# A change to a kernel

A Trainium2 kernel in raw Bass. Each change is traced through the code before it is run; then its result is given, and at the end why.

## The inputs

From the reference program:

~~~python
D_MODEL = 1024
BATCH = 1
SEQ = 512
DEPTH = 2
N_EVEN = (DEPTH + 1) // 2
N_ODD = DEPTH // 2
D_FF = 2816
RMS_EPS = 1e-6
ROPE_THETA = 10000.0
GLA_HEADS = 4
GLA_DK = 64
GLA_DV = 128
GLA_GATE_RANK = 16
GLA_GATE_TAU = 16.0
GLA_CHUNK = 64
POOL_WINDOWS = (2, 4, 8, 16)
POOL_GROUPS = 4
POOL_GROUP_DIM = 128
POOL_DIM = POOL_GROUPS * POOL_GROUP_DIM
ATT_HEADS = 8
ATT_KV_HEADS = 2
ATT_HEAD_DIM = 128
IDX_HEADS = 4
IDX_DIM = 64
TOPK_MAX = 256
Q_BLOCK = 128
EVEN_SIZES = (GLA_HEADS * GLA_DK, GLA_HEADS * GLA_DK, GLA_HEADS * GLA_DV, GLA_HEADS * GLA_DV, GLA_GATE_RANK, POOL_DIM)
EVEN_IN = sum(EVEN_SIZES)
EVEN_SPLITS = tuple(int(s) for s in np.cumsum(EVEN_SIZES)[:-1])
EVEN_MIX = GLA_HEADS * GLA_DV + POOL_DIM
ODD_SIZES = (ATT_HEADS * ATT_HEAD_DIM, ATT_KV_HEADS * ATT_HEAD_DIM, ATT_KV_HEADS * ATT_HEAD_DIM, IDX_HEADS * IDX_DIM, IDX_DIM, IDX_HEADS)
ODD_IN = sum(ODD_SIZES)
ODD_SPLITS = tuple(int(s) for s in np.cumsum(ODD_SIZES)[:-1])
CHUNK = 64
def setup_inputs(seed=0):
    out = dict(first_inputs(seed))
    for name, value in second_inputs(seed + 1).items():
        if name != "x":
            out[name + "_2"] = value
    return out
def setup_inputs(seed=0):
    import zlib
    import numpy as np
    out = dict(_drawn_inputs(seed))
    spreads = {}
    factors = {'ffn1_norm': 3.213,
     'ffn2_norm': 4.175,
     'gla_out_norm': 14.901,
     'pool_scale': 10.645,
     'final_norm': 2.782,
     'ada_b_2': 3.18,
     'a_norm_w_2': 3.113,
     'b_qn_w_2': 8.0,
     'b_kn_w_2': 8.0}
    for name, (base, spread) in spreads.items():
        noise = np.random.default_rng([zlib.crc32(name.encode()), seed]).standard_normal(out[name].shape)
        drawn = base * np.exp(spread * noise) if base else spread * noise
        out[name] = __import__('jax').numpy.asarray(drawn.astype(out[name].dtype))
    for name, factor in factors.items():
        out[name] = (out[name] * factor).astype(out[name].dtype)
    return out
~~~

## The kernel

This version passes the check below. Parts that the changes do not touch are left out, as marked.

~~~python
from contextlib import ExitStack
import concourse.bass as bass
from concourse import mybir
ALU = mybir.AluOpType
ACT = mybir.ActivationFunctionType
AX = mybir.AxisListType
F32 = mybir.dt.float32
F32R = mybir.dt.float32r
I32 = mybir.dt.int32
P = 128
T = 512
D = 1024
KT = D // P
TT = T // P
# ... lines 15 to 24 left out
GLA_CH = T // GLA_CHUNK
# ... lines 26 to 28 left out
GDN_QK, GDN_HEADS, GDN_DH, CONV = 8, 16, 128, 4
GDN_QW, GDN_VW = GDN_QK * GDN_DH, GDN_HEADS * GDN_DH
GDN_Z, GDN_B = 2 * GDN_QW + GDN_VW, 2 * GDN_QW + 2 * GDN_VW
FOX_HEADS, FOX_DH = 16, 64
INV_BLOCK = 16
INV_PART = 64
RAW, SPLIT, BANKS = 4, 4, 4
# ... lines 36 to 55 left out
        first = BASE[f"ffn{f}"][0] + AHEAD
        n += max(0, min(b - first, 4 * ADA_TURNS))
    return n
def raw_of(b):
    return b + ada_loads_before(b)
# ... lines 61 to 63 left out
class Steps:
    def __init__(self, sem, names, lead=0):
        self.sem, self.names, self.n, self.lead = sem, list(names), len(names), lead
        self.at = {name: k + 1 + lead for k, name in enumerate(self.names)}
        assert len(self.at) == self.n
        self.next = 0
    def done(self, name):
        assert self.names[self.next % self.n] == name, (name, self.names[self.next % self.n])
        self.next += 1
        return self.sem, 1
    def after(self, name, turn=0):
        return self.sem, turn * self.n + self.at[name]
    def turns_before(self, turn):
        return self.sem, turn * self.n + self.lead
def col(i, n=1, step=T):
    return bass.ds(i * step, n * step)
def first_and_second_block(nc, a, out):
    with ExitStack() as ctx:
        def sem(name):
            return ctx.enter_context(nc.semaphore(name))
        cursor = [16512]
        def sb(name, cols, dt=F32, parts=P):
            at = cursor[0]
            cursor[0] += -(-cols * 4 // 32) * 32
            return nc.alloc_sbuf_tensor_at(name, [parts, cols], dt, offset=at)
        hres = sb("hres", KT * T)
        x_hi, x_lo = sb("x_hi", KT * T, F32R), sb("x_lo", KT * T, F32R)
        w_raw = [sb(f"w_raw{s}", D) for s in range(RAW)]
        w_hi = [sb(f"w_hi{s}", D, F32R) for s in range(SPLIT)]
        w_lo = [sb(f"w_lo{s}", D, F32R) for s in range(SPLIT)]
        sumsq, rstd = sb("sumsq", T), sb("rstd", T)
        arena = cursor[0]
        cursor[0] += 48 * T * 4
        def tile(name, k, n=1, dt=F32):
            assert k + n <= 48
            return nc.alloc_sbuf_tensor_at(name, [P, n * T], dt, offset=arena + k * T * 4)
# ... lines 100 to 106 stand in the diff
        sumsq_w = rstd
        ada_lo = sumsq
        ident_r, ones_r, causal_r = sb("ident_r", P, F32R), sb("ones_r", P, F32R), sb("causal_r", P, F32R)
        fox_pick = sb("fox_pick", FOX_HEADS)
        eye16, own_block = sb("eye16", INV_BLOCK), sb("own_block", INV_PART // INV_BLOCK)
        ident, ones, ones64 = sb("ident", P), sb("ones", P), sb("ones64", P)
# ... lines 113 to 117 left out
        gate_w = sb("gate_w", 256, parts=16)
# ... lines 119 to 124 left out
        eps_c, half_pi, nfox_b, dt_b, neg_a, eps2_c, eps_q = (small[:, k:k + 1] for k in range(7))
        std4, rs4 = (small[:, 56 + 8 * k:64 + 8 * k] for k in range(2))
# ... lines 127 to 134 left out
        bank = [ctx.enter_context(nc.psum_tensor(f"bank{k}", [P, T], F32)) for k in range(8)]
        w_loaded = [sem(f"w_loaded{s}") for s in range(RAW)]
        part_loaded = sem("part_loaded")
        w_hi_done = sem("w_hi_done")
        w_lo_done = sem("w_lo_done")
        block_done = sem("block_done")
# ... lines 141 to 145 left out
        eps_made, cond_made = sem("eps_made"), sem("cond_made")
        squared, sum_added = sem("squared"), sem("sum_added")
        squared_w, sum_added_w, sw_made, sw_squared = sem("squared_w"), sem("sum_added_w"), sem("sw_made"), sem("sw_squared")
# ... lines 149 to 154 stand in the diff
        ada_made, ada_added, ada_summed = sem("ada_made"), sem("ada_added"), sem("ada_summed")
        normed = sem("normed")
        mod_done = sem("mod_done")
# ... lines 158 to 160 left out
        block = ctx.enter_context(nc.Block())
        pe_, act_, dve_, pool_, sp_ = nc.tensor, nc.scalar, nc.vector, nc.gpsimd, nc.sync
        def load_raw(sp, raw, src, i=0, n=0, cols=(0, P), kts=KT):
            sp.wait_ge(w_lo_done, raw + 1 + i * n)
            dst = w_raw[raw % RAW].rearrange("p (k c) -> p k c", c=P)[:, 0:kts, cols[0]:cols[1]]
            sp.dma_start(dst, src).then_inc(w_loaded[raw % RAW], 16)
        def load(sp, b, src, i=0, n=0, cols=(0, P), kts=KT):
            load_raw(sp, raw_of(b), src, i, n, cols, kts)
        def load_parts(sp, b, before, parts):
            raw = raw_of(b)
            sp.wait_ge(w_lo_done, raw + 1)
            for k, (src, (c0, c1)) in enumerate(parts):
# ... lines 173 to 176 left out
                else:
                    sp.dma_start(dst, src).then_inc(w_loaded[raw % RAW], 16)
        def loaded(raw, i=0, n=0):
            return w_loaded[raw % RAW], 16 * (raw // RAW + 1) + i * (16 * n // RAW)
        def split_hi(act, b, i=0, n=0, raws=None):
            raw = raw_of(b)
            act.wait_ge(*loaded(raw, i, n if raws is None else raws))
            act.wait_ge(block_done, b + 1 + i * n)
            act.activation(w_hi[b % SPLIT][:], w_raw[raw % RAW][:], ACT.Copy).then_inc(w_hi_done, 1)
        def split_lo(dve, b, i=0, n=0):
# ... lines 187 to 193 stand in the diff
            for kk, kt in enumerate(kts):
                if part is not None and kk // (KT // parts) != part:
# ... lines 196 to 201 stand in the diff
                mm.then_inc(block_done, 1)
        def x_of(buf):
            return lambda kt: buf[:, kt * T:kt * T + T]
        def weight_cols(w, i, k0=0, k1=KT):
            return w.rearrange("(k p) n -> p k n", p=P)[:, k0:k1, i]
        def in_turns(eng, count, body):
            turns = count // 4
            if turns > 1:
                with eng.Fori(0, turns) as i:
# ... lines 211 to 220 left out
        def project_pe(pe, run, b0, t0, count, r=None, begun=0):
# ... lines 222 to 230 left out
            for u in range(begun, min(count, 4)):
                if u == begun and r is not None:
                    one(u, 0, 0, 0)
                    spread_pe(pe, r)
# ... lines 235 to 237 left out
            if count > 4:
                with pe.Fori(1, count // 4) as i:
                    for u in range(4):
                        one(u, i, 4)
                for u in range(count // 4 * 4, count):
# ... lines 243 to 253 stand in the diff
                dve.wait_ge(block_done, SPLIT + b0 + u + 1 + i * n)
                take(u + i * n, bank[(t0 + u) % BANKS][:]).then_inc(tile_free, 1)
            in_turns(dve, count, one)
        def cuts(kts):
            return [range(k, min(k + KT, kts)) for k in range(0, kts, KT)]
        def down_sp(sp, w, b0, kts):
            parts = cuts(kts)
            with sp.Fori(0, KT // 4) as i:
                for q in range(4):
                    for m, ks in enumerate(parts):
                        load(sp, b0 + q * len(parts) + m, weight_cols(w, bass.ds(i * (4 * P) + q * P, P), ks[0], ks[-1] + 1),
                             i, 4 * len(parts), kts=len(ks))
# ... lines 266 to 273 left out
        def down_pe(pe, b0, t0, kts, hi, lo, h_sem, h_count):
            parts = cuts(kts)
            with pe.Fori(0, KT // 4) as i:
                for q in range(4):
                    pe.wait_ge(tile_free, t0 + q + 1 + i * 4)
                    for m, ks in enumerate(parts):
                        if q == 0:
                            pe.wait_ge(h_sem, h_count - (kts - 1 - ks[-1]))
                        products(pe, b0 + q * len(parts) + m, bank[(t0 + q) % BANKS][:], x_of(hi), x_of(lo), ks,
                                 m == 0, m == len(parts) - 1, i, 4 * len(parts))
        def down_dve(dve, b0, t0, kts, scale, after=None):
            n = len(cuts(kts))
            for q in range(KT):
# ... lines 287 to 290 left out
                dve.wait_ge(block_done, SPLIT + b0 + q * n + n)
                r = hres[:, q * T:q * T + T]
                s = scale if isinstance(scale, float) else scale[:, q:q + 1]
                dve.scalar_tensor_tensor(r, bank[(t0 + q) % BANKS][:], s, r, ALU.mult, ALU.add).then_inc(tile_free, 1)
# ... lines 295 to 301 stand in the diff
                    act.wait_ge(sw_made, 1)
                if r:
# ... lines 304 to 310 stand in the diff
            act.activation((sq[k % 2] if k else sumsq)[:], x, ACT.Square).then_inc(squared, 1)
            if r == W_NORM:
                act.activation((sq_w[k % 2] if k else sumsq_w)[:], x, ACT.Square, scale=sw[:, k:k + 1]).then_inc(squared_w, 1)
# ... lines 314 to 323 stand in the diff
                    if k > 1:
# ... lines 325 to 380 stand in the diff
            act.activation(x_hi[:, x], hres[:, x], ACT.Copy, scale=gain[:, k:k + 1]).then_inc(x_hi_done, 1)
        def fold_act(act, gain, r, ready, count0):
            def after(k):
                fold_hi(act, gain, k, ready, count0)
                square_act(act, r, k, ready, count0)
            return after
        def fold_dve(dve, gain, run, ready, count0):
            def after(k):
                dve.wait_ge(ready, count0 + k)
                dve.wait_ge(x_hi_done, KT * run + k + 1)
                x = slice(k * T, k * T + T)
                dve.scalar_tensor_tensor(x_lo[:, x], hres[:, x], gain[:, k:k + 1], x_hi[:, x].bitcast(F32),
                                         ALU.mult, ALU.subtract).then_inc(x_ready, 1)
            return after
        def weights_act(act):
            act.wait_ge(sw_squared, 1)
            act.activation(sw[:], sw[:], ACT.Sqrt, bias=eps_c).then_inc(sw_made, 1)
        def folded_act(act, r):
            std_act(act, r)
            act.wait_ge(rstd_in_bank, r + 1)
            act.activation(rstd[:], bank[4][:], ACT.Copy).then_inc(rstd_done, 1)
        def folded_dve(dve, r):
# ... lines 403 to 414 stand in the diff
                hi = x_hi[:, k * T:k * T + T].bitcast(F32)
                dve.scalar_tensor_tensor(x_lo[:, k * T:k * T + T], xn[k % 2][:], shift[:, k:k + 1], hi,
                                         ALU.add, ALU.subtract).then_inc(x_ready, 1)
            for k in range(KT):
                if k >= 2:
                    low(k - 2)
                    dve.wait_ge(x_ready, KT * run + k - 1)
                dve.scalar_tensor_tensor(xn[k % 2][:], hres[:, k * T:k * T + T], gain[:, k:k + 1], bank[4][:],
                                         ALU.mult, ALU.mult).then_inc(xn_done, 1)
            low(KT - 2)
            low(KT - 1)
        def final_norm_dve(dve):
            dve.wait_ge(final_in_bank, 1)
            for k in range(KT):
                x = hres[:, k * T:k * T + T]
                dve.scalar_tensor_tensor(x, x, par[:, R_FINAL + k:R_FINAL + k + 1], bank[7][:], ALU.mult, ALU.mult).then_inc(normed, 1)
# ... lines 431 to 500 left out
        def ffn_pe(pe, f, run, r, begun=0):
# ... lines 502 to 546 left out
        def ffn_dve(dve, f, r, after, first=None):
# ... lines 548 to 581 left out
        class Gla:
# ... lines 583 to 595 left out
            e_mid, e_end, e_all, end = ([gla_cols[:, (2 * k + m) * GLA_CH:(2 * k + m + 1) * GLA_CH] for m in range(2)] for k in range(4))
# ... lines 597 to 631 left out
        def gla_pe(pe, run, r):
# ... lines 633 to 733 left out
            def part(q, kts, first, last):
# ... lines 735 to 756 left out
        def gla_act(act, r, after):
# ... lines 758 to 828 left out
            def high(h):
                act.wait_ge(*G.dve.after(f"og{h}" if h < 4 else f"pw{h - 4}"))
                act.activation(h_hi[:, h * T:h * T + T], G.out(h)[:], ACT.Copy).then_inc(*s.done(f"hi{h}"))
# ... lines 832 to 837 left out
        def gla_dve(dve, r, after):
            G, s = Gla, Gla.dve
            def taken(n):
                u = GLA_BLOCKS.index(n)
                split_lo(dve, G.b0 + u + AHEAD)
                dve.wait_ge(block_done, SPLIT + G.b0 + u + 1)
                out = G.a_lr if n == "a" else {"q": G.q, "k": G.k, "v": G.v, "g": G.g, "u": G.u}[n[0]][int(n[1])]
                dve.tensor_tensor(out[:], gla_bank(n)[:], rstd[:], ALU.mult).then_inc(tile_free, 1)
# ... lines 846 to 893 left out
            def normed(h):
                dve.wait_ge(*G.act.after(f"rs{h}"))
                dve.tensor_tensor(G.o_n[h][:], G.o_n[h][:], G.o_rs[h][:], ALU.mult).then_inc(*s.done(f"on{h}"))
# ... lines 897 to 922 left out
            def low(h):
                dve.wait_ge(*G.act.after(f"hi{h}"))
                x = slice(h * T, h * T + T)
                dve.tensor_tensor(h_lo[:, x], G.out(h)[:], h_hi[:, x].bitcast(F32), ALU.subtract).then_inc(*s.done(f"lo{h}"))
# ... lines 927 to 970 left out
        class Dsa:
# ... lines 972 to 975 left out
            bias = [tile(f"dsa_bias{t}", 16 + t, dt=F32R) for t in range(TT)]
# ... lines 977 to 979 left out
            part = [tile(f"dsa_part{m}", (47, 46)[m]) for m in range(2)]
# ... lines 981 to 1130 left out
        def dsa_act(act, r, after):
# ... lines 1132 to 1177 left out
            def high(n):
                t, _, g, _ = dsa_unit(n * DSA_GROUP)
                act.wait_ge(*H.pe.after(f"pv{n * DSA_GROUP + DSA_GROUP - 1}"))
                act.activation(by_heads(h_hi, t, g), heads3(dsa_out(n)), ACT.Copy).then_inc(*H.act.done(f"hi{n}"))
# ... lines 1182 to 1195 left out
        def dsa_dve(dve, r, after):
# ... lines 1197 to 1210 left out
            def taken(u, dst):
                split_lo(dve, S.b0 + u + AHEAD)
                dve.wait_ge(block_done, SPLIT + S.b0 + u + 1)
                dve.tensor_tensor(dst[:], bank[(S.t0 + u) % BANKS][:], rstd[:], ALU.mult).then_inc(tile_free, 1)
# ... lines 1215 to 1284 left out
            def low(n):
                t, _, g, _ = dsa_unit(n * DSA_GROUP)
                dve.wait_ge(*H.act.after(f"hi{n}"))
                dve.tensor_tensor(by_heads(h_lo, t, g), heads3(dsa_out(n)), by_heads(h_hi, t, g).bitcast(F32), ALU.subtract).then_inc(*H.dve.done(f"lo{n}"))
# ... lines 1289 to 1327 left out
        class Gdn:
            b0, t0 = BASE["gdn"]
            o_hi, o_lo = ([tile(f"gdn_o_{n}{h}", k + h, dt=F32R) for h in range(2)] for n, k in (("hi", 0), ("lo", 2)))
            gb, dec, eg_row = ([tile(f"gdn_{n}{h}", k + h) for h in range(2)] for n, k in (("gb", 4), ("dec", 6), ("eg_row", 8)))
            sq, dn_off = ([tile(f"gdn_{n}{h}", k + h) for h in range(2)] for n, k in (("sq", 10), ("dn_off", 12)))
# ... lines 1333 to 1337 left out
            zs = [tile(f"gdn_zs{h}", 18 + h) for h in range(2)]
            v_tok, kdec, qdec, attnT, E, Pw, W1, W2, W3, W5 = (
# ... lines 1340 to 1347 left out
            rows_saved, gb_loaded, out_done, halves_begun = (sem(f"gdn_{n}") for n in ("rows_saved", "gb_loaded", "out_done", "halves_begun"))
            prep_pe = Steps(sem("gdn_prep_pe"), ["turn", "last"])
            prep_act = Steps(sem("gdn_prep_act"), ["beta", "x", "ax", "ex", "ln", "ea", "eg", "egl", "kd"])
            prep_dve = Steps(sem("gdn_prep_dve"), ["sp", "g", "cum", "last_row", "beta", "gt", "diff", "neg_eg", "negb", "pick"])
            prep_pool = Steps(sem("gdn_prep_pool"), ["gates", "ones", "reset", "zero"])
        class GdnAt:
            def __init__(self, kind, m=0):
                self.kind, self.m = kind, m
                names = {"front": "q k v0 v1", "first": "q k v0 v1 z0 z1", "mid": "q k v0 v1 Oa Ob z0 z1", "last": "z0 z1 Oa Ob", "end": "Oa Ob"}[kind].split()
                self.b = Gdn.b0 + {"front": 1, "first": 5, "mid": 11 + 8 * m, "last": 59, "end": 63}[kind]
                self.t = Gdn.t0 + {"front": 1, "first": 5, "mid": 11 + 14 * m, "last": 95, "end": 105}[kind]
                self.block = {n: self.b + k for k, n in enumerate(names)}
                outs = [x for n in names for x in ([f"O{q}" for q in range(KT)] if n == "Oa" else [] if n == "Ob" else [n])]
                self.tile = {n: self.t + k for k, n in enumerate(outs)}
            def bank(self, n):
                return bank[self.tile[n] % BANKS]
            def free(self, n, i):
                return tile_free, self.tile[n] + 1 + i * 28
            def taken(self, n, i):
                return tile_free, BANKS + self.tile[n] + 1 + i * 28
            def through(self, n, i):
                return block_done, SPLIT + self.block[n] + 1 + i * 16
# ... lines 1370 to 1377 left out
        GDN_SPLITS = {"first": {"start": "q", "vc": "k", "f": "v0", "f2": "v1", "at": "z0", "end": "z1"},
                      "mid": {"start": "q", "vc": "k", "f": "v0", "f2": "v1", "at": "Oa", "vn3": "Ob", "end": "z0 z1"},
                      "last": {"start": "z0", "f": "z1", "f2": "Oa", "vn3": "Ob"}}
        GDN_STEPS = INV_BLOCK - 1
        GDN_EARLY = ("q", "k", "v0")
        class GdnNext:
            pe = Steps(sem("gdn_next_pe"), ["sum_q", "sum_k"])
            act = Steps(sem("gdn_next_act"), ["cw0", "cw1", "cs0", "cw2", "cs1", "sq_q", "sq_k", "cw3", "ss_q", "ss_k", "cs2", "cs3",
                                              "ln_q", "ln_k", "rs_q", "rs_k", "eg_0", "eg_1", "dec_0", "dec_1"])
            dve = Steps(sem("gdn_next_dve"), [f"c{n}{u}" for u in range(4) for n in "ab"])
            pool = Steps(sem("gdn_next_pool"), both(["da", "db"]) + ["n_k", "n_q"] + both(["dn", "in", "off"]))
# ... lines 1389 to 1394 stand in the diff
                       + [n for t in range(TT) for n in (both([f"ks{t}"]) if t else []) + both([f"vn{t}"])
                          + [f"{n}{t}_{h}" for h in range(2) for n in (["o", "ds"] if t < TT - 1 else ["o"])]]
                       + both(["sum"]))
            act = Steps(sem("gdn_act"), ["kc", "vc_0", "vc_1", "fa", "fb", "c", "f2a", "y", "bt", "ct"]
                        + [n for t in range(TT) for n in both([f"vn{t}"])] + both(["sq", "oc"]))
            dve = Steps(sem("gdn_dve"), both(["m", "in", "E", "at"]) + [f"{n}{k}" for k in range(GDN_STEPS) for n in ("ta", "tb")]
                        + ["P", "PT", "ga", "gb", "ha", "hb", "f2b", "va", "vb", "at"]
                        + [n for t in range(TT) for n in (both([f"r{t}"]) if t else []) + (both([f"s{t}"]) if t < TT - 1 else [])])
            pool = Steps(sem("gdn_pool"), both(["qd"]) + ["eye"] + both(["kd"]))
        def gdn_turns(eng, body):
            body(0, None, 0, GdnAt("first"))
# ... lines 1406 to 1414 left out
        def first(h):
            return bank[(4, 7)[h]]
# ... lines 1417 to 1465 left out
        def gdn_pe(pe, run):
# ... lines 1467 to 1492 left out
            def out_tile(at, i, p, q):
                pe.wait_ge(*at.free(f"O{q}", i))
                if q == 0:
                    pe.wait_ge(*GdnOut.dve.after("lo_1", p))
                out = at.bank(f"O{q}")
                for h, n in enumerate(("Oa", "Ob")):
                    b = at.block[n]
                    if q == 0:
                        pe.wait_ge(w_lo_done, RAW + raw_of(b) + 1 + i * 16)
                    x, s = slice(q * P, q * P + P), b % SPLIT
                    pe.matmul(out[:], w_hi[s][:, x], G.o_hi[h][:], start=h == 0, stop=False)
                    pe.matmul(out[:], w_hi[s][:, x], G.o_lo[h][:], start=False, stop=False)
                    mm = pe.matmul(out[:], w_lo[s][:, x], G.o_hi[h][:], start=False, stop=h == 1)
                    if q == KT - 1:
                        mm.then_inc(block_done, 1)
                if q < KT - 1:
                    mm.then_inc(G.out_done, 1)
# ... lines 1510 to 1532 left out
            def turn(j, p, i, at):
# ... lines 1534 to 1620 left out
                            pe.matmul(first(h)[:, 2 * P:3 * P], G.kdec[h][:, x], new, start=True, stop=True).then_inc(*H.pe.done(f"ds{t}_{h}"))
                    beside(f"ds{t}" if t < TT - 1 else f"o{t}")
                for h in range(2):
# ... lines 1624 to 1631 stand in the diff
        def gdn_conv(u, odd):
            return (Gdn.qT, Gdn.kT[odd], Gdn.vT[0], Gdn.vT[1])[u]
        GDN_CONV = ("q", "k", "v0", "v1")
        def gdn_act(act, after):
            G, N, H, s = Gdn, GdnNext, GdnTurn, Gdn.prep_act
            project_act(act, G.b0, 1)
            act.wait_ge(tile_free, BANKS + G.t0 + 1)
# ... lines 1639 to 1641 left out
            act.activation(G.x[r, :], G.raw[r, :], ACT.Identity, bias=dt_b[r, :]).then_inc(*s.done("x"))
            act.activation(G.ax[r, :], G.raw[r, :], ACT.Abs, bias=dt_b[r, :]).then_inc(*s.done("ax"))
            act.wait_ge(*s.after("ax"))
            act.preload_act_table_set("natural_log_exp_and_others")
            act.activation(G.ex[r, :], G.ax[r, :], ACT.Exp, scale=-1.0).then_inc(*s.done("ex"))
            act.wait_ge(*s.after("ex"))
            act.activation(G.ax[r, :], G.ex[r, :], ACT.Ln, bias=1.0).then_inc(*s.done("ln"))
            act.activation(neg_a[r, :], neg_a[r, :], ACT.Exp).then_inc(*s.done("ea"))
            def split(at, i, n):
                split_hi(act, at.block[n] + AHEAD, i, 16)
            def conv(u, j, i, at, odd):
                act.wait_ge(*at.through(GDN_CONV[u], i))
                act.activation(gdn_conv(u, odd)[:], at.bank(GDN_CONV[u])[:], ACT.Copy, scale=par[:, gdn_tap(3, u, j)]).then_inc(*N.act.done(f"cw{u}"))
            def silu(u, i, at, odd):
                x = gdn_conv(u, odd)
                act.wait_ge(*at.taken(GDN_CONV[u], i))
                act.activation(x[:], x[:], ACT.Silu).then_inc(*N.act.done(f"cs{u}"))
            def squares(j, odd, p=None):
                if p is not None:
                    act.wait_ge(*GdnOut.dve.after("lo_1", p))
                for u in range(2):
                    act.wait_ge(*N.act.after(f"cs{u}", j))
                    act.activation(G.sq[u][:], gdn_conv(u, odd)[:], ACT.Square).then_inc(*N.act.done(f"sq_{'qk'[u]}"))
            def sums(j):
                for u, n in enumerate("qk"):
                    act.wait_ge(*N.pe.after(f"sum_{n}", j))
                    act.activation(G.sq[u][:], second(u)[:], ACT.Copy).then_inc(*N.act.done(f"ss_{n}"))
            def roots(j):
                act.preload_act_table_set("natural_log_exp_and_others")
                for n, x, scale, eps in (("q", G.sq[0], GDN_DH, eps_q), ("k", G.sq[1], 1.0, eps_c)):
                    act.wait_ge(*N.act.after(f"ss_{n}", j))
                    act.activation(x[:], x[:], ACT.Ln, bias=eps, scale=float(scale)).then_inc(*N.act.done(f"ln_{n}"))
                for u, n in enumerate("qk"):
                    act.wait_ge(*N.act.after(f"ln_{n}", j))
                    act.activation(G.sq[u][:], G.sq[u][:], ACT.Exp, scale=-0.5).then_inc(*N.act.done(f"rs_{n}"))
            def gate_rows(j):
                act.wait_ge(G.gb_loaded, j * 32 + 32)
                for h in range(2):
                    act.activation(G.eg_row[h][:], G.gb[h][:], ACT.Exp).then_inc(*N.act.done(f"eg_{h}"))
# ... lines 1681 to 1708 left out
            def inverse_roots(p):
                O = GdnOut
                act.preload_act_table_set("natural_log_exp_and_others")
                for h in range(2):
                    act.wait_ge(*H.pe.after(f"sum_{h}", p))
                    act.activation(G.W5[h][:], first(h)[:], ACT.Ln, bias=eps_c, scale=1.0 / P).then_inc(*O.act.done(f"ln_{h}"))
                for h in range(2):
                    act.wait_ge(*O.act.after(f"ln_{h}", p))
                    act.activation(G.W5[h][:], G.W5[h][:], ACT.Exp, scale=-0.5).then_inc(*O.act.done(f"rs_{h}"))
# ... lines 1718 to 1721 left out
            def high(p):
                for h in range(2):
                    act.wait_ge(*GdnOut.dve.after(f"o_{h}", p))
                    act.activation(G.o_hi[h][:], G.sq[h][:], ACT.Copy).then_inc(*GdnOut.act.done(f"hi_{h}"))
            def turn(j, p, i, at):
                pe, dve, pool, own = ((lambda n, S=S: act.wait_ge(*S.after(n, j))) for S in (H.pe, H.dve, H.pool, H.act))
                odd, more = 1 - gdn_odd(at), at.kind != "last"
                def run(step, out, src, f, **kw):
# ... lines 1730 to 1774 left out
                else:
                    for h in range(2):
                        gate(h, at.through(f"z{h}", i), at.bank(f"z{h}"), (tile_free, BANKS + at.tile[f"z{h}"]))
                pe("at")
                run("ct", G.T[a, :, b], halves(first(1)[a]), ACT.Copy)
                if more:
                    sums(j + 1)
                splits("at")
# ... lines 1783 to 1788 stand in the diff
                            pe(f"o{t - 2}_{h}")
                            pe(f"ds{t - 2}_{h}")
                        run(f"vn{t}_{h}", G.W1[h][:, (1 + t % 2) * P:(2 + t % 2) * P], first(h)[:, (t % 2) * P:(t % 2) * P + P], ACT.Copy,
                            scale=G.beta[:, bass.ds((j * 2 + h) * TT + t, 1)])
                    splits(f"vn{t}")
                    if more and t == 0:
                        silu(3, i, at, odd)
                    if more and t == 1:
                        roots(j + 1)
                    if more and t == 2:
                        gate_rows(j + 1)
                for h in range(2):
                    pe(f"o{TT - 1}_{h}")
                    run(f"sq_{h}", G.W3[h][:], second(h)[:], ACT.Square)
                for h in range(2):
                    if more:
                        act.wait_ge(*N.pool.after("n_q", j + 1))
                    run(f"oc_{h}", G.sq[h][:], second(h)[:], ACT.Copy, scale=par[:, R_GDNN:R_GDNN + 1])
                if more:
                    decays(j + 1)
# ... lines 1809 to 1818 stand in the diff
                after(q)
        def gdn_dve(dve):
# ... lines 1821 to 1845 left out
            def out_tile(at, i, p, q):
                dve.wait_ge(*(at.through("Ob", i) if q == KT - 1 else (G.out_done, p * (KT - 1) + (q + 1))))
                h = hres[:, q * T:q * T + T]
                dve.scalar_tensor_tensor(h, at.bank(f"O{q}")[:], mod[:, 2 * KT + q:2 * KT + q + 1], h, ALU.mult, ALU.add).then_inc(tile_free, 1)
# ... lines 1850 to 1860 left out
            dve.tensor_tensor(G.diff, bank[5][:, 0:64], G.g, ALU.subtract).then_inc(*s.done("diff"))
# ... lines 1862 to 1873 left out
            def normed(p):
                for h in range(2):
                    dve.wait_ge(*GdnOut.act.after(f"rs_{h}", p))
                    dve.wait_ge(*H.act.after(f"oc_{h}", p))
                    dve.tensor_tensor(G.sq[h][:], G.sq[h][:], G.W5[h][:], ALU.mult).then_inc(*GdnOut.dve.done(f"on_{h}"))
            def gated(p, gates):
                for h in range(2):
                    dve.wait_ge(*GdnOut.dve.after(f"on_{h}", p))
                    dve.wait_ge(*gates[h])
                    dve.tensor_tensor(G.sq[h][:], G.sq[h][:], G.zs[h][:], ALU.mult).then_inc(*GdnOut.dve.done(f"o_{h}"))
            def low(p):
                for h in range(2):
                    dve.wait_ge(*GdnOut.act.after(f"hi_{h}", p))
                    dve.tensor_tensor(G.o_lo[h][:], G.sq[h][:], G.o_hi[h][:].bitcast(F32), ALU.subtract).then_inc(*GdnOut.dve.done(f"lo_{h}"))
            def turn(j, p, i, at):
                pe, act, pool, own = ((lambda n, S=S: dve.wait_ge(*S.after(n, j))) for S in (H.pe, H.act, H.pool, H.dve))
                odd, more = 1 - gdn_odd(at), at.kind != "last"
                def done(step):
                    return H.dve.done(step)
# ... lines 1893 to 1968 left out
                dve.tensor_copy(G.T[a, :, a], halves(first(0)[a])).then_inc(*done("at"))
# ... lines 1970 to 1972 left out
                if not more and p is not None:
                    dve.wait_ge(tile_free, BANKS + at.tile["O0"])
                    outs(0, 1)
                splits("at")
                for t in range(TT):
# ... lines 1978 to 1997 left out
                    if more:
# ... lines 1999 to 2002 left out
                splits("end")
            gdn_turns(dve, turn)
# ... lines 2005 to 2013 stand in the diff
            split(end, 0, "Ob")
        def gdn_pool(pool):
            G, N, H, s = Gdn, GdnNext, GdnTurn, Gdn.prep_pool
            pool.wait_ge(x_ready, KT * 7)
            pool.memset(G.gates[:], 0.0).then_inc(*s.done("gates"))
            pool.memset(G.reset[:], 1.0).then_inc(*s.done("ones"))
            pool.wait_ge(*s.after("ones"))
# ... lines 2021 to 2023 left out
            def front(j, odd):
# ... lines 2025 to 2027 left out
                for h in range(2):
                    pool.wait_ge(*N.pool.after(f"da_{h}", j))
                    pool.tensor_tensor(t3(G.dec[h]), t3(G.dec[h]), by_col(G.g, j * 2 + h), ALU.subtract).then_inc(*N.pool.done(f"db_{h}"))
                for u, n in ((1, "k"), (0, "q")):
                    x = gdn_conv(u, odd)
                    pool.wait_ge(*N.act.after(f"rs_{n}", j))
                    pool.tensor_tensor(x[:], x[:], G.sq[u][:], ALU.mult).then_inc(*N.pool.done(f"n_{n}"))
# ... lines 2035 to 2064 left out
        class Fox:
# ... lines 2066 to 2071 left out
            sq, sd = ([tile(f"fox_{n}{k}", t + k) for k in range(2)] for n, t in (("sq", 31), ("sd", 33)))
            p_all, pT = [tile(f"fox_p{h}", 36 + 3 * h, 3) for h in range(2)], [tile(f"fox_pT{k}", 42 + k) for k in range(2)]
            gated = tile("fox_gated", 46)
# ... lines 2075 to 2120 left out
        def fox_next_pe(pe, n, j, m, i):
            F, N = Fox, FoxNext
            k, part = divmod(n, 4)
# ... lines 2124 to 2167 left out
        def fox_next_dve(dve, n, j, m, i, scored):
# ... lines 2169 to 2172 left out
            def normed(k, x, row):
                n = "qk"[k]
                dve.wait_ge(*N.act.after(f"rs_{n}", j))
                dve.scalar_tensor_tensor(x[:], x[:], par[:, row:row + 1], F.sd[k][:], ALU.mult, ALU.mult).then_inc(*N.dve.done(f"n_{n}"))
# ... lines 2177 to 2277 left out
        def fox_act(act, after):
# ... lines 2279 to 2301 left out
            def turn(j, i, m, last):
                act.preload_act_table_set("natural_log_exp_and_others")
                for n in range(16):
                    if not last and n < 8:
                        fox_next_act(act, n, j + 1, m + 1, i, H.pe.after("s7", j))
                    if n < 8:
                        act.wait_ge(*H.dve.after(f"nm{n}", j))
                        act.activation(fox_p(n), bank[4 + n % 2][:, 0:fox_keys(n)], ACT.Exp, bias=nmax[:, n:n + 1],
                                       scale=FOX_DH ** -0.5, accum_out=rowsum[:, n:n + 1]).then_inc(*H.act.done(f"ex{n}"))
# ... lines 2311 to 2326 left out
        def fox_dve(dve, after):
# ... lines 2328 to 2331 left out
            for n in range(16):
# ... lines 2333 to 2339 left out
                if n == 9:
# ... lines 2341 to 2346 left out
                    for q in (32, 96):
                        low = dve.scalar_tensor_tensor(F.c_parts[q:q + 32, :], F.cum[q:q + 32, :], -(FOX_DH ** 0.5), F.hi48[q:q + 32, :].bitcast(F32),
# ... lines 2349 to 2521 left out
        def start_dve(dve):
# ... lines 2523 to 2534 left out
            low = fold_dve(dve, gain(R_FFN1), 0, x_taken, 1)
# ... lines 2536 to 2557 left out
        def end_sp(sp):
            for b in range(BLOCKS, BLOCKS + AHEAD):
                load(sp, b, weight_cols(a["b_w_out_2"][0], slice(0, P)))
            for t in range(TT):
                for h in range(2):
                    sp.wait_ge(out_taken[h], t + 1)
                    x = slice(h * T, h * T + T)
                    sp.dma_start(out[0, t * P:t * P + P, x], y[:, t * D + h * T:t * D + h * T + T]).then_inc(out_stored, 16)
            sp.wait_ge(out_stored, 2 * 16 * TT)
        def end_act(act, r):
            gain = par[:, R_FINAL2:R_FINAL2 + KT]
            def after(k):
                if k == KT - 1:
                    act.activation(small[:, 72 + r % 8:73 + r % 8], eps_c, ACT.Sqrt)
                act.wait_ge(tile_free, resid("fox") + k)
                x = slice(k * T, k * T + T)
                act.activation(y_T[:, x], hres[:, x], ACT.Copy, scale=gain[:, k:k + 1]).then_inc(out_normed, 1)
# ... lines 2575 to 2581 stand in the diff
                copy(y[:, x], bank[OUT_BANKS[TT * h + t]][:], rs4[:, t:t + 1]).then_inc(out_taken[h], 1)
        def end_dve(dve, r):
            rs_dve(dve, r)
# ... lines 2585 to 2675 left out
        @block.tensor
        def _(pe):
            start_pe(pe)
            ffn_pe(pe, 0, 0, 0, 2)
            pe.wait_ge(consts_made, consts_total[2])
            gla_pe(pe, 1, 1)
            ffn_pe(pe, 1, 2, 2)
# ... lines 2683 to 2693 stand in the diff
        'gla_gate_w', 'gla_gate_b', 'gla_out_norm', 'pool_w', 'pool_scale', 'even_w_out', 'odd_w_in', 'odd_w_out',
        'final_norm', 'c_2', 'norm_w_2', 'ada_w_2', 'ada_b_2', 'a_w_in_2', 'a_conv_w_2', 'a_A_log_2', 'a_dt_bias_2',
        'a_norm_w_2', 'a_w_out_2', 'b_w_in_2', 'b_f_bias_2', 'b_qn_w_2', 'b_kn_w_2', 'b_w_out_2', 'final_norm_w_2']
# ... lines 2697 to 2715 left out
~~~

## The check

Each version is built for the chip and then run in the instruction-level simulator with its race detector on. The run must end, and the outputs must be finite and agree with the reference within bounds. A version can fail by a data race, a semaphore race, a deadlock, NaN or inf, wrong values, a read of memory that it has not written, or a refusal by the build. The simulator fills memory that was never written with NaN and refuses most reads of bytes that still belong to an earlier tile.

## Change 1, to the kernel above

~~~diff
--- before.py
+++ after.py
@@ -100,7 +100,7 @@
         h_hi, h_lo = tile("h_hi", 0, FT, F32R), tile("h_lo", FT, FT, F32R)
         gate_s = [tile(f"gate_s{s}", 44 + s) for s in range(2)]
         prod = [tile(f"prod{s}", 46 + s) for s in range(2)]
-        xn = [tile(f"xn{s}", 46 + s) for s in range(2)]
+        xn = [tile(f"xn{s}", 4 + s) for s in range(2)]
         sq = [tile(f"sq{k}", 46 + k) for k in range(2)]
         diag = [tile(f"diag{k}", 44 + k) for k in range(2)]
         sq_w = [tile(f"sq_w{k}", 44 + k) for k in range(2)]
@@ -149,6 +149,7 @@
         mean_done, std_done, rs_done = sem("mean_done"), sem("std_done"), sem("rs_done")
         diag_done, rstd_in_bank, rstd_done = sem("diag_done"), sem("rstd_in_bank"), sem("rstd_done")
         final_in_bank = sem("final_in_bank")
+        weighted_done, shift_log = sem("weighted_done"), sem("shift_log")
         xn_done, x_hi_done, x_ready = sem("xn_done"), sem("x_hi_done"), sem("x_ready")
         silu_done, prod_done = sem("silu_done"), sem("prod_done")
         h_hi_done, h_ready = sem("h_hi_done"), sem("h_ready")
@@ -187,7 +188,7 @@
             dve.wait_ge(w_hi_done, b + 1 + i * n)
             s = b % SPLIT
             dve.tensor_tensor(w_lo[s][:], w_raw[raw_of(b) % RAW][:], w_hi[s][:].bitcast(F32), ALU.subtract).then_inc(w_lo_done, 1)
-        def products(pe, b, out, rhs_hi, rhs_lo, kts, first, last, i=0, n=0, part=None, parts=2, raws=None):
+        def products(pe, b, out, rhs_hi, rhs_lo, kts, first, last, i=0, n=0, part=None, parts=2, raws=None, low=None):
             if not part:
                 pe.wait_ge(w_lo_done, RAW + raw_of(b) + 1 + i * (n if raws is None else raws))
             s = b % SPLIT
@@ -196,6 +197,8 @@
                     continue
                 w = slice(kk * P, kk * P + P)
                 for m, (lhs, rhs) in enumerate(((w_hi[s], rhs_hi), (w_hi[s], rhs_lo), (w_lo[s], rhs_hi))):
+                    if low is not None and m == 1:
+                        pe.wait_ge(x_ready, low)
                     mm = pe.matmul(out, lhs[:, w], rhs(kt), start=first and kk == 0 and m == 0,
                                    stop=last and kk == len(kts) - 1 and m == 2)
             if part is None or part == parts - 1:
@@ -243,11 +246,12 @@
                     one(u, 0, 0)
         def first_product(pe, run, b0, t0, count=1):
             for k in range(KT):
-                pe.wait_ge(x_ready, KT * run + k + 1)
+                pe.wait_ge(x_hi_done, KT * run + k + 1)
                 for u in range(count):
                     if k == 0:
                         pe.wait_ge(tile_free, t0 + u + 1)
-                    products(pe, b0 + u, bank[(t0 + u) % BANKS][:], x_of(x_hi), x_of(x_lo), range(KT), True, True, part=k, parts=KT)
+                    products(pe, b0 + u, bank[(t0 + u) % BANKS][:], x_of(x_hi), x_of(x_lo), range(KT), True, True, part=k, parts=KT,
+                             low=None if u else KT * run + k + 1)
         def project_dve(dve, b0, t0, count, take):
             def one(u, i, n):
                 split_lo(dve, b0 + u + AHEAD, i, n)
@@ -295,7 +299,14 @@
             if after:
                 after(KT - 1)
         W_NORM = 6
+        SHIFTED = (6, 7)
+        def sums_before(r):
+            return (KT - 2) * r - sum(n < r for n in SHIFTED)
+        def sums_of(r):
+            return KT - 2 - (r in SHIFTED)
         def square_act(act, r, k, ready, count0):
+            if r in SHIFTED and k == KT - 1:
+                act.preload_act_table_set("natural_log_exp_and_others")
             act.wait_ge(ready, count0 + k)
             if k == 0:
                 if r == W_NORM:
@@ -304,7 +315,7 @@
                     act.wait_ge(mean_done, r)
                 act.wait_ge(*ada_idle(r))
             if k >= 3:
-                act.wait_ge(sum_added, (KT - 2) * r + k - 2)
+                act.wait_ge(sum_added, sums_before(r) + k - 2)
                 if r == W_NORM:
                     act.wait_ge(sum_added_w, k - 2)
             x = hres[:, k * T:k * T + T]
@@ -314,10 +325,10 @@
         def ada_idle(r):
             return ada_added, 1 + 3 * 4 * ADA_TURNS * (2 if r >= W_NORM else 1 if r >= 4 else 0)
         def sums_pool(pool, r):
-            for k in range(1, KT - 1):
+            for k in range(1, sums_of(r) + 1):
                 pool.wait_ge(squared, KT * r + k + 1)
                 if k > 1:
-                    pool.wait_ge(sum_added, (KT - 2) * r + k - 1)
+                    pool.wait_ge(sum_added, sums_before(r) + k - 1)
                 pool.tensor_tensor(sumsq[:], sumsq[:], sq[k % 2][:], ALU.add).then_inc(sum_added, 1)
                 if r == W_NORM:
                     pool.wait_ge(squared_w, k + 1)
@@ -325,56 +336,53 @@
                         pool.wait_ge(sum_added_w, k - 1)
                     pool.tensor_tensor(sumsq_w[:], sumsq_w[:], sq_w[k % 2][:], ALU.add).then_inc(sum_added_w, 1)
         def mean_pe(pe, r):
-            pe.wait_ge(sum_added, (KT - 2) * (r + 1))
+            pe.wait_ge(sum_added, sums_before(r + 1))
             for t in range(TT):
                 pe.matmul(bank[4][:, t:t + 1], sumsq[:, t * P:t * P + P], ones[:, 0:1], start=t == 0, stop=False, skip_group_check=True)
-            if r == W_NORM:
-                pe.wait_ge(sum_added_w, KT - 2)
-                for t in range(TT):
-                    pe.matmul(bank[4][:, TT + t:TT + t + 1], sumsq_w[:, t * P:t * P + P], ones[:, 0:1], start=False, stop=False, skip_group_check=True)
             pe.wait_ge(squared, KT * (r + 1))
             for t in range(TT):
                 mm = pe.matmul(bank[4][:, t:t + 1], sq[1][:, t * P:t * P + P], ones[:, 0:1], start=False, stop=True, skip_group_check=True)
+            mm.then_inc(mean_done, 1)
+        def shifted_pe(pe, r):
             if r == W_NORM:
+                pe.wait_ge(sum_added_w, KT - 3)
+                pe.matmul(bank[4][:], ones[:], sumsq_w[:], start=True, stop=False)
+                pe.wait_ge(squared_w, KT - 1)
+                pe.matmul(bank[4][:], ones[:], sq_w[0][:], start=False, stop=False)
                 pe.wait_ge(squared_w, KT)
-                for t in range(TT):
-                    mm = pe.matmul(bank[4][:, TT + t:TT + t + 1], sq_w[1][:, t * P:t * P + P], ones[:, 0:1], start=False, stop=True, skip_group_check=True)
-            mm.then_inc(mean_done, 1)
+                pe.matmul(bank[4][:], ones[:], sq_w[1][:], start=False, stop=True).then_inc(weighted_done, 1)
+            out = bank[7 if r == W_NORM else 4]
+            pe.wait_ge(sum_added, sums_before(r + 1))
+            pe.matmul(out[:], ones[:], sumsq[:], start=True, stop=False)
+            pe.wait_ge(squared, KT * r + KT - 1)
+            pe.matmul(out[:], ones[:], sq[0][:], start=False, stop=False)
+            pe.wait_ge(squared, KT * (r + 1))
+            pe.matmul(out[:], ones[:], sq[1][:], start=False, stop=True).then_inc(mean_done, 1)
+        def shifted_root(act, x, eps, log, done):
+            act.activation(x[:], x[:], ACT.Ln, bias=eps, scale=1.0 / D).then_inc(shift_log, 1)
+            act.wait_ge(shift_log, log)
+            act.activation(x[:], x[:], ACT.Exp, scale=-0.5).then_inc(done, 1)
+        def scaled(r):
+            return r + 1 - sum(n <= r for n in SHIFTED)
         def std_act(act, r, warm=True):
             if warm:
                 act.activation(small[:, 72 + r % 8:73 + r % 8], eps_c, ACT.Sqrt)
             act.wait_ge(mean_done, r + 1)
-            std = act.activation(std4[:, 0:TT], bank[4][:, 0:TT], ACT.Sqrt, bias=eps_c, scale=1.0 / D)
-            if r == W_NORM:
-                std = act.activation(std4[:, TT:2 * TT], bank[4][:, TT:2 * TT], ACT.Sqrt, bias=eps2_c, scale=1.0 / D)
-            std.then_inc(std_done, 1)
+            act.activation(std4[:, 0:TT], bank[4][:, 0:TT], ACT.Sqrt, bias=eps_c, scale=1.0 / D).then_inc(std_done, 1)
         def rs_dve(dve, r):
-            dve.wait_ge(std_done, r + 1)
-            n = 2 * TT if r == W_NORM else TT
-            dve.reciprocal(rs4[:, 0:n], std4[:, 0:n]).then_inc(rs_done, 1)
-            dve.wait_ge(rs_done, r + 1)
+            dve.wait_ge(std_done, scaled(r))
+            dve.reciprocal(rs4[:, 0:TT], std4[:, 0:TT]).then_inc(rs_done, 1)
+            dve.wait_ge(rs_done, scaled(r))
         def diagonal(dve, out, cols):
             by_tile = [P, TT, P]
             return dve.tensor_tensor(out[:, :].rearrange("p (t c) -> p t c", c=P), ident[:, :].rearrange("p (t c) -> p t c", t=1).to_broadcast(by_tile),
                                      cols.rearrange("p (t c) -> p t c", c=1).to_broadcast(by_tile), ALU.mult)
         def spread_dve(dve, r):
             rs_dve(dve, r)
-            if r == W_NORM:
-                diagonal(dve, diag[0], rs4[:, TT:2 * TT]).then_inc(diag_done, 1)
-                diagonal(dve, diag[1], rs4[:, 0:TT]).then_inc(diag_done, 1)
-            else:
-                diagonal(dve, diag[0], rs4[:, 0:TT]).then_inc(diag_done, 1)
-        def spreads(r):
-            return r + 1 + (r >= W_NORM)
+            diagonal(dve, diag[0], rs4[:, 0:TT]).then_inc(diag_done, 1)
         def spread_pe(pe, r):
-            if r == W_NORM:
-                pe.wait_ge(diag_done, spreads(r) - 1)
-                pe.matmul(bank[4][:], ones[:], diag[0][:], start=True, stop=True).then_inc(rstd_in_bank, 1)
-                pe.wait_ge(diag_done, spreads(r))
-                pe.matmul(bank[7][:], ones[:], diag[1][:], start=True, stop=True).then_inc(final_in_bank, 1)
-            else:
-                pe.wait_ge(diag_done, spreads(r))
-                pe.matmul(bank[4][:], ones[:], diag[0][:], start=True, stop=True).then_inc(rstd_in_bank, 1)
+            pe.wait_ge(diag_done, r + 1)
+            pe.matmul(bank[4][:], ones[:], diag[0][:], start=True, stop=True).then_inc(rstd_in_bank, 1)
         def fold_hi(act, gain, k, ready, count0):
             act.wait_ge(ready, count0 + k)
             x = slice(k * T, k * T + T)
@@ -403,12 +411,19 @@
             spread_dve(dve, r)
             dve.wait_ge(rstd_done, r + 1)
         def norm_act(act, r, run, shift):
-            std_act(act, r)
+            if r == W_NORM:
+                act.wait_ge(weighted_done, 1)
+                shifted_root(act, bank[4], eps2_c, 1, rstd_in_bank)
+            else:
+                act.wait_ge(mean_done, r + 1)
+                shifted_root(act, bank[4], eps_c, 3, rstd_in_bank)
             for k in range(KT):
                 act.wait_ge(xn_done, KT * (run - FOLDED) + k + 1)
                 act.activation(x_hi[:, k * T:k * T + T], xn[k % 2][:], ACT.Identity, bias=shift[:, k:k + 1]).then_inc(x_hi_done, 1)
+                if r == W_NORM and k == 2:
+                    act.wait_ge(mean_done, r + 1)
+                    shifted_root(act, bank[7], eps_c, 2, final_in_bank)
         def norm_dve(dve, r, run, gain, shift):
-            spread_dve(dve, r)
             dve.wait_ge(rstd_in_bank, r + 1)
             def low(k):
                 dve.wait_ge(x_hi_done, KT * run + k + 1)
@@ -1389,6 +1404,9 @@
         class GdnOut:
             act = Steps(sem("gdn_out_act"), both(["ln", "rs", "hi"]))
             dve = Steps(sem("gdn_out_dve"), both(["on", "o", "lo"]))
+        class GdnEnd:
+            act = Steps(sem("gdn_end_act"), ["ln_0", "rs_0", "ln_1", "rs_1", "hi_0", "hi_1"])
+            dve = Steps(sem("gdn_end_dve"), ["on_0", "o_0", "on_1", "o_1", "lo_0", "lo_1"])
         class GdnTurn:
             pe = Steps(sem("gdn_pe"), ["kt", "kk", "qk", "vt_0", "vt_1"] + [f"sel{g}" for g in range(4)]
                        + ["f", "g", "c", "f2", "v", "y", "at"]
@@ -1624,8 +1642,31 @@
                     act(f"sq_{h}")
                     pe.matmul(first(h)[:], ones[:], G.W3[h][:], start=True, stop=True).then_inc(*H.pe.done(f"sum_{h}"))
             gdn_turns(pe, turn)
-            for q in range(KT):
-                out_tile(GdnAt("end"), 0, GDN_QK - 1, q)
+            at = GdnAt("end")
+            def share(q, h):
+                b, out, x = at.block[("Oa", "Ob")[h]], at.bank(f"O{q}"), slice(q * P, q * P + P)
+                if h == 0:
+                    pe.wait_ge(*at.free(f"O{q}", 0))
+                if q == 0:
+                    pe.wait_ge(w_lo_done, RAW + raw_of(b) + 1)
+                    pe.wait_ge(*GdnEnd.act.after(f"hi_{h}"))
+                s = b % SPLIT
+                pe.matmul(out[:], w_hi[s][:, x], G.o_hi[h][:], start=h == 0, stop=False)
+                mm = pe.matmul(out[:], w_lo[s][:, x], G.o_hi[h][:], start=False, stop=False)
+                if q == 0:
+                    pe.wait_ge(*GdnEnd.dve.after(f"lo_{h}"))
+                mm = pe.matmul(out[:], w_hi[s][:, x], G.o_lo[h][:], start=False, stop=h == 1)
+                if q == KT - 1:
+                    mm.then_inc(block_done, 1)
+                elif h == 1:
+                    mm.then_inc(G.out_done, 1)
+            for q in range(4):
+                share(q, 0)
+            for q in range(4):
+                share(q, 1)
+            for q in range(4, KT):
+                for h in range(2):
+                    share(q, h)
         def gdn_tap(tap, u, j):
             row = R_CONV + 32 * tap
             return bass.ds((j + row) if u == 0 else (j + (row + GDN_QK)) if u == 1 else (j * 2 + (row + 2 * GDN_QK + u - 2)), 1)
@@ -1783,6 +1824,8 @@
                 if more:
                     silu(2, i, at, odd)
                 for t in range(TT):
+                    if not more and t == TT - 1:
+                        act.preload_act_table_set("natural_log_exp_and_others")
                     for h in range(2):
                         pe(f"vn{t}_{h}")
                         if t >= 2:
@@ -1809,10 +1852,17 @@
                 splits("end")
             act.wait_ge(*G.prep_dve.after("negb"))
             gdn_turns(act, turn)
-            inverse_roots(GDN_QK - 1)
             end = GdnAt("end")
+            E = GdnEnd
+            for h in range(2):
+                act.wait_ge(*H.pe.after(f"sum_{h}", GDN_QK - 1))
+                act.activation(G.W5[h][:], first(h)[:], ACT.Ln, bias=eps_c, scale=1.0 / P).then_inc(*E.act.done(f"ln_{h}"))
+                act.wait_ge(*E.act.after(f"ln_{h}"))
+                act.activation(G.W5[h][:], G.W5[h][:], ACT.Exp, scale=-0.5).then_inc(*E.act.done(f"rs_{h}"))
+            for h in range(2):
+                act.wait_ge(*E.dve.after(f"o_{h}"))
+                act.activation(G.o_hi[h][:], G.sq[h][:], ACT.Copy).then_inc(*E.act.done(f"hi_{h}"))
             split(end, 0, "Oa")
-            high(GDN_QK - 1)
             for q in range(KT):
                 if q == KT - 1:
                     split(end, 0, "Ob")
@@ -2005,9 +2055,17 @@
             p = GDN_QK - 1
             end = GdnAt("end")
             last = GdnAt("last")
-            normed(p)
-            gated(p, [last.taken(f"z{h}", 0) for h in range(2)])
-            low(p)
+            E = GdnEnd
+            for h in range(2):
+                dve.wait_ge(*E.act.after(f"rs_{h}"))
+                dve.wait_ge(*H.act.after(f"oc_{h}", p))
+                dve.tensor_tensor(G.sq[h][:], G.sq[h][:], G.W5[h][:], ALU.mult).then_inc(*E.dve.done(f"on_{h}"))
+                dve.wait_ge(*E.dve.after(f"on_{h}"))
+                dve.wait_ge(*last.taken(f"z{h}", 0))
+                dve.tensor_tensor(G.sq[h][:], G.sq[h][:], G.zs[h][:], ALU.mult).then_inc(*E.dve.done(f"o_{h}"))
+            for h in range(2):
+                dve.wait_ge(*E.act.after(f"hi_{h}"))
+                dve.tensor_tensor(G.o_lo[h][:], G.sq[h][:], G.o_hi[h][:].bitcast(F32), ALU.subtract).then_inc(*E.dve.done(f"lo_{h}"))
             split(end, 0, "Oa")
             for q in range(KT):
                 out_tile(end, 0, p, q)
@@ -2575,7 +2633,7 @@
                 square_act(act, r, k, tile_free, resid("fox"))
             return after
         def end_rows(eng, r, h, copy):
-            eng.wait_ge(rs_done, r + 1)
+            eng.wait_ge(rs_done, scaled(r))
             for t in range(TT):
                 eng.wait_ge(out_turned, TT * h + t + 1)
                 x = slice(t * D + h * T, t * D + h * T + T)
@@ -2683,11 +2741,9 @@
             ffn_pe(pe, 2, 3, 3)
             dsa_pe(pe, 4, 4)
             ffn_pe(pe, 3, 5, 5)
-            mean_pe(pe, 6)
-            spread_pe(pe, 6)
+            shifted_pe(pe, 6)
             gdn_pe(pe, 6)
-            mean_pe(pe, 7)
-            spread_pe(pe, 7)
+            shifted_pe(pe, 7)
             fox_pe(pe, 7)
             end_pe(pe, 8)
 _INS = ['x', 'positions', 'ffn1_norm', 'ffn1_wi', 'ffn1_wo', 'mix_norm', 'ffn2_norm', 'ffn2_wi', 'ffn2_wo', 'even_w_in',
~~~

### Trace

1. The diff, in order.
 - `xn` moves from arena tiles 46,47 to 4,5.
 - New semaphores are `weighted_done` and `shift_log`.
 - `products` gets `low`, and `first_product` waits on `x_hi_done`, with `x_ready` before the x_lo matmul.
 - `SHIFTED`, `sums_before` and `sums_of` change the `sum_added` counts. The ACT table is preloaded.
 - `mean_pe` loses its weighted part. `shifted_pe` writes banks 4 and 7. `shifted_root` does Ln and Exp in PSUM.
 - `scaled` renumbers `std_done` and `rs_done`. `spread_*` is simplified.
 - `norm_act` and `norm_dve` use the banks directly.
 - `GdnEnd` steps replace `GdnOut` for the last pair. PE `share` reorders the end tiles. ACT now does `hi` before `split(end, 0, "Oa")`.
 - The main PE program calls `shifted_pe(6)` and `shifted_pe(7)`.

2. `sum_added` counts. For r=0..6, `sums_before` is 6r, so r=6 gives 36. r=7 gives 42-1=41, r=8 gives 48-2=46, and r=9 gives 54-2=52. At r=6 the pool runs k=1..5 and reaches 41. At r=7 it goes from 41 to 46. At r=8 it runs k=1..6 and reaches 52. `square_act` k=6 waits before+4, meaning sq[0] of k=4 is consumed. k=7 waits before+5, meaning sq[1] of k=5 is consumed. The sixth sum is no longer needed by any square, and PE takes sq[0] (k=6) and sq[1] (k=7) itself. All eight terms are counted once: sumsq holds k=0..5.

3. The weighted sum. `sum_added_w` reaches 5 = KT-3, and k=7 of `square_act` waits `sum_added_w` 5. PE adds sq_w[0] after `squared_w` 7 and sq_w[1] after 8. Complete as well.

4. Can a later square overwrite sq or sumsq while PE reads them? k=0 waits `mean_done, r`. `mean_done` gets one increment per r: 6 after r=5, then 7, 8, 9. At r=6 the increment sits on the last matmul, after the weighted ones, and the Trainium skill's TensorE page says matmuls complete in program order. Safe.

5. `shifted_pe` operands: fp32 ones [128,128] by fp32 [128,512] fill one bank, with start only on the first of three. The result is the sum over partitions, broadcast to all output partitions. Ln(x/D+eps) then Exp(-0.5·) gives the reciprocal root. ACT may read and write PSUM in fp32. eps2_c stays with the weighted sum and eps_c with the plain one.

6. `shift_log`: bank 4 at r=6 makes it 1 and waits 1, bank 7 makes it 2 and waits 2, r=7 makes it 3 and waits 3. All increments are on ACT with the wait between Ln and Exp. `rstd_in_bank` has six PE increments, then 7 and 8 from ACT. The DVE waits are 7 and 8, and the ACT increments follow PE work that follows the older ones. No ambiguous count.

7. Bank conflicts at r=6. DVE reads bank 4 while PE may be writing bank 7, and ACT roots bank 7 after `mean_done` 7. Those are different banks. `final_norm_dve` waits `final_in_bank, 1`, attached to the Exp. Does ACT stall before giving DVE what it needs? ACT at k=2 has already signalled x_hi 0..2, and it waits only for PE's sum, whose inputs were squared beforehand. PE's `first_product` comes after that sum in its stream, so there is no cycle.

8. `scaled`: r=5 gives 6, and r=8 gives 9-2=7. `std_done` is incremented by r=0..5 and 8, thus 7, and `rs_done` the same. `end_rows` uses `scaled(r)`. `diag_done` is r+1 for r<6, one increment each.

9. `xn` at 4,5, run 6. The former holder is h_hi of the ffn, read by PE in the down projection. xn is written after `rstd_in_bank`, hence after all squares of the finished residual, hence after those matmuls. The next holder is Gdn.gb, loaded only after the first projection's gates. That projection's block needs `x_ready` for k=7, whose DVE increment is on the last xn read. In the other direction, at r=7, gb's readers (the exp rows on ACT, the decay on pool) feed turn 7, which precedes the end tiles and the squares. Fox's use of tiles 4,5 is in left-out lines. Fox results taken from projections come after the same `x_ready`.
 Why the move matters: xn at 46,47 would race at r=6 with PE's plain sum reading sq, because DVE starts after `weighted_done`. Tiles 4,5 do not overlap it.

10. Other tiles 44..47 and rstd after r=6: `gdn_pool` waits `x_ready` 56, which needs x_hi of k=7, which ACT emits after its `mean_done` 7 wait. Ordered.

11. `first_product`. For u=0, m=0 reads x_hi after `x_hi_done`, m=1 waits `x_ready` KT*run+k+1, and m=2 uses w_lo, guarded by `w_lo_done` at part 0. For u>0, `low=None`, but PE has already passed that wait for this k. Run 6, k=0: 49 and 49; k=7: 56 and 56. DVE `low(k)` waits only ACT, so PE's finer wait adds no cycle. `block_done` still implies all of x_lo was read and ready.

12. `GdnEnd` orders. ACT emits ln_0, rs_0, ln_1, rs_1, hi_0, hi_1, matching the names. DVE emits on_0, o_0, on_1, o_1, lo_0, lo_1, matching too. ACT's roots need only sum_h. The hi steps need o_h, which need rs_h, oc_h and the z gates. No cycle.

13. The removed order: `high` used to follow `split(end, 0, "Oa")`, whose `block_done` wait may have covered PE's last read of o_hi for pair 6. Can hi_0 now overwrite o_hi while PE reads it? PE's out tiles for pair 6 are issued inside the "last" turn, and the `sum_h` matmuls are the last lines of `turn`. ACT waits `H.pe.after("sum_0", 7)` and sum_1 before hi, and matmuls complete in program order. `lo_h` follows `hi_h`, so o_lo is covered as well.

14. `share`. h=0 for q=0..3 opens four groups in four different banks, each with a `free` wait. h=1 continues with start=False, and stop comes on its last matmul. Each output gets hi·hi, lo·hi and hi·lo for both heads. `lo_h` is waited at q=0 and holds for later q. `out_done` increments at h=1 in order q=0..6, giving 50..56, which match DVE's p*7+q+1. O4's bank needs O0 taken; its `out_done` was issued before share(4,0). Oa's `block_done` comes at share(7,0), before Ob's, so ACT's "Ob" split before q=7 can proceed.

15. End weights. Block 64 needs its `w_lo_done` at share(0,1); its split belongs to the "last" turn's `f2` place if AHEAD is 3. AHEAD is left out; with a smaller value, the end Oa split, which depends only on an earlier block, supplies it.

16. Tables: the preloads name the set holding both exp and ln, and no Sqrt falls between them and the roots.

17. Every count and ordering that can be followed closes. The riskiest new access is the early `hi_h` write of o_hi, closed by the wait on `sum_h`. Second is xn in tiles 4,5 against unseen Fox tiles. Four more semaphores are unlikely to exceed the 256 on the core, of which some are reserved. The forecast is a pass.

Verdict before the run: it passes the check (chance of passing: 82 in 100).

### Result

The version passed the check. It also gave the right result on a Trainium2 chip.

## Why change 1 passed

A near version failed with a data race:

~~~text
RaceCondition: Single-core race (core 0)
WRITE(xn0_72) without proper synchronization with prior op READ(sq0_74) which is PE instruction #8054, but this WRITE is only synchronized with PE instructions through #8052.
Prior Instruction I-15020 :  PE Matmult wait:S[squared]>=55 out=[dt.float32@bank7_set:[[512, 128], [1, 512]]] in=[dt.float32@sq0_74_set:[[512, 128], [1, 512]], dt.float32@ones_87_set:[[128, 128], [1, 128]]] start_tensor_calc=False stop_tensor_calc=False tile_size=(128, 128) tile_position=(0, 0) 
[cut]
~~~

From that version to this one:

~~~diff
--- before.py
+++ after.py
@@ -101,5 +101,5 @@
         gate_s = [tile(f"gate_s{s}", 44 + s) for s in range(2)]
         prod = [tile(f"prod{s}", 46 + s) for s in range(2)]
-        xn = [tile(f"xn{s}", 46 + s) for s in range(2)]
+        xn = [tile(f"xn{s}", 4 + s) for s in range(2)]
         sq = [tile(f"sq{k}", 46 + k) for k in range(2)]
         diag = [tile(f"diag{k}", 44 + k) for k in range(2)]
~~~

At r=6 the easiest place to break is the scratch `xn`. `shifted_pe` signals `weighted_done` and only then issues the plain sum into bank 7, including the reads of `sq[0]` after `squared` 55 and `sq[1]` after 56. `norm_act` roots bank 4 as soon as `weighted_done` is 1 and increments `rstd_in_bank`; `norm_dve` waits only for that before writing `xn[0]`. So those writes are ordered with PE only up to the weighted sum.

`xn = [tile(f"xn{s}", 4 + s) for s in range(2)]` keeps this right: tiles 4,5 do not overlap `sq` at 46,47. The earlier holder `h_hi` has been read by PE before the finished residual is squared. `Gdn.gb` comes later; its load lines are left out.

The near version differs only in `46 + s`. The message names a write of `xn0` against PE #8054, a matmul into bank 7 reading `sq0` with `squared` >= 55, with ordering only through #8052. That gap likely is the increment on the last weighted matmul followed by the `sumsq` matmul. The rule, from code and message: a semaphore that a matmul increments covers PE work up to that matmul, not later matmuls.

The trace in hindsight. The forecast was right. Step 9 decided it: it said that `xn` at 46,47 "would race at r=6 with PE's plain sum reading sq", which is the near version's message. Step 15 has one false clause: "with a smaller value, the end Oa split" supplies the block. The block is Gdn.b0+64; with AHEAD 2 it is split at the last turn's "Ob", 62+2, in place `vn3`, and the end "Oa" split fits only AHEAD 1. Steps 9 (load of `gb`, Fox tiles), 13 (place of pair 6's out tiles) and 15 (AHEAD) rested on left-out lines. The pass settles those doubts for the simulated run.

To carry over. When a norm's completion signal is moved ahead of part of its sums, check that the scratch written after that signal does not share tiles with squares that the later matmuls still read.
